# A change to a kernel

A Trainium2 kernel in raw Bass. Each change is traced through the code before it is run; then its result is given, and at the end why.

## The inputs

From the reference program:

~~~python
D_MODEL = 1024
BATCH = 1
SEQ = 512
DEPTH = 1
N_ATTN_HEADS = 8
HEAD_DIM = 64
ATTN_WIDTH = N_ATTN_HEADS * HEAD_DIM
N_CONV_GROUPS = 8
CONV_GROUP_DIM = 64
CONV_WIDTH = N_CONV_GROUPS * CONV_GROUP_DIM
CONV_KSIZE = 3
D_FF = 2816
Q_BLOCK = 128
N_SUBLAYERS = 3
N_MOD = 3
EPS = 1e-6
FFN_RES_WEIGHT = 0.5
MIX_IN_WIDTH = 3 * CONV_WIDTH + 3 * ATTN_WIDTH + 2 * D_MODEL
CHUNK = 64
PLE_DIM = 256
GMLP_GROUPS = 8
GMLP_GROUP_DIM = 128
GMLP_WIDTH = GMLP_GROUPS * GMLP_GROUP_DIM
GMLP_BLOCK = 128
FOX_HEADS = 16
FOX_HEAD_DIM = 64
FOX_WIDTH = FOX_HEADS * FOX_HEAD_DIM
CONV_WIDTH_2 = 3
N_BRANCH = 2
IN_COLS = 2 * GMLP_WIDTH + 3 * FOX_WIDTH + FOX_HEADS + N_BRANCH * D_MODEL
_drawn_inputs = setup_inputs
def setup_inputs(seed=0):
    out = dict(first_inputs(seed))
    for name, value in second_inputs(seed + 1).items():
        if name != "x":
            out[name + "_2"] = value
    return out
def setup_inputs(seed=0):
    import zlib
    import numpy as np
    out = dict(_drawn_inputs(seed))
    spreads = {}
    factors = {'norm1_g': 8.0,
     'norm2_g': 6.278,
     'b_merge': 8.0,
     'norm3_g': 45.82,
     'norm_mix_g_2': 4.313,
     'gmlp_ln_g_2': 8.0,
     'gmlp_ln_b_2': 8.0,
     'norm_ffn_g_2': 12.215,
     'conv_b_2': 12.459,
     'norm_ple_g_2': 200.0,
     'norm_final_g_2': 22.534,
     'gmlp_b_s_2': 3.014,
     'p_2': 8.0,
     'w_ple_2': 8.0,
     'w_ple_gate_2': 8.0}
    for name, (base, spread) in spreads.items():
        noise = np.random.default_rng([zlib.crc32(name.encode()), seed]).standard_normal(out[name].shape)
        drawn = base * np.exp(spread * noise) if base else spread * noise
        out[name] = __import__('jax').numpy.asarray(drawn.astype(out[name].dtype))
    for name, factor in factors.items():
        out[name] = (out[name] * factor).astype(out[name].dtype)
    return out
~~~

## The kernel

This version passes the check below. Parts that the changes do not touch are left out, as marked.

~~~python
from contextlib import ExitStack
import numpy as np
import concourse.bass as bass
import concourse.mybir as mybir
F32 = mybir.dt.float32
F32R = mybir.dt.float32r
BF16 = mybir.dt.bfloat16
OP = mybir.AluOpType
FN = mybir.ActivationFunctionType
AX = mybir.AxisListType
D = 1024
S = 512
FF = 2816
KD = D // 128
# ... lines 15 to 27 left out
SHIFT1, SCALE1, GATE1, SHIFT2, SCALE2, GATE2, SHIFT3, SCALE3, GATE3 = range(9)
MOD_ORDER = [SCALE1, SHIFT1, GATE1, SCALE2, SHIFT2, GATE2, SCALE3, SHIFT3, GATE3]
# ... lines 30 to 39 left out
class Queue:
# ... lines 41 to 45 left out
    def after(self, *tokens):
        need = {}
        for t in _flat(list(tokens)):
            need[t[0]] = max(need.get(t[0], 0), t[1])
        for source, value in need.items():
            if self.seen.get(source, 0) < value:
                self.engine.wait_ge(source.sem, value)
                self.seen[source] = value
        return self.engine
    def count(self, instruction):
        instruction.then_inc(self.sem, 1)
        self.n += 1
        return (self, self.n)
class Slot:
    def __init__(self, nc, name):
        self.sem = nc.alloc_semaphore(name)
        self.n = 0
    def move(self, queue, out, in_, *tokens):
        queue.after(*tokens).dma_start(out, in_).then_inc(self.sem, 16)
        self.n += 16
        return (self, self.n)
class Ring:
    def __init__(self, nc, name, n, dma=False, free=None):
        self.n = n
        self.at = 0
        self.free = [free] * n
        self.held = [None] * n
        self.slots = [Slot(nc, f"{name}{i}") for i in range(n)] if dma else None
# ... lines 74 to 79 left out
class Split:
    def __init__(self, hi, lo, n, read=None):
        self.hi, self.lo = hi, lo
        self.ready = [None] * n
# ... lines 84 to 86 left out
class Weights:
    NRAW, NSPLIT, AHEAD, EXTRA = 4, 4, 3, 2
    def __init__(self, k, order):
        self.k, self.order = k, order
        self.slots = [Slot(k.nc, f"w{i}") for i in range(self.NRAW)]
        n = len(order)
        self.loaded = [None] * n
        self.ready = [None] * n
        self.used = [None] * n
        self.next_load = self.next_split = self.at = 0
        self.lows = []
    def load(self):
# ... lines 99 to 104 left out
        free = self.ready[c - self.NRAW] if c >= self.NRAW else None
        self.loaded[c] = self.slots[i].move(self.k.sync, self.k.WRAW[:, i, :width], ap, free)
    def split(self, lows=None, load=True):
# ... lines 108 to 111 left out
        free = None
# ... lines 113 to 119 left out
        t = k.act.count(k.act.after(self.loaded[c], free).activation(hi, raw, FN.Copy))
        lows = lows or k.dve
        def low():
            self.ready[c] = lows.count(lows.after(self.loaded[c], t, free).tensor_tensor(
                lo, raw, hi.bitcast(F32), OP.subtract))
            if load:
                self.load()
        self.lows.append(low)
    def finish(self):
        lows, self.lows = self.lows, []
        for f in lows:
            f()
    def get(self, tag, ahead=None):
        c = self.at
        assert self.order[c][0] == tag, (self.order[c][0], tag)
        self.at += 1
        last = min(c + (self.AHEAD if ahead is None else ahead), len(self.order) - 1)
        while self.next_split <= last:
            if self.loaded[self.next_split] is None:
                self.finish()
            self.split()
        if self.ready[c] is None:
            self.finish()
        return c
    def prepare(self, n, lows=None, load=True):
        while self.next_split < min(self.at + n, len(self.order)):
            if self.loaded[self.next_split] is None:
                self.finish()
            self.split(lows, load)
        self.finish()
# ... lines 150 to 173 left out
    k.free[b] = list(tokens)
# ... lines 175 to 181 left out
def defer(k, *fs):
    step(k)
    k.W.finish()
# ... lines 185 to 190 left out
def feature_chunk(k, tag, src, n, evac, base=0):
    c = k.W.get(tag)
    b = take_bank(k)
    k.pe.after(k.W.ready[c], k.free[b])
    wh, wl = k.W.parts(c)
    for i in range(n):
        assert src.ready[base + i] is not None
        k.pe.after(src.ready[base + i])
# ... lines 199 to 202 left out
    k.W.used[c] = src.read = t
    run_hook(k)
    defer(k, lambda: evac(b, t))
def feature_group(k, tags, src, n, evacs, order=None):
    cs = [k.W.get(tag, ahead=3 - i) for i, tag in enumerate(tags)]
    banks = [take_bank(k) for _ in tags]
    parts = [k.W.parts(c) for c in cs]
    tokens = []
    for a, i in order or [(a, i) for i in range(n) for a in range(len(tags))]:
        b, (wh, wl) = banks[a], parts[a]
        assert src.ready[i] is not None
        k.pe.after(k.W.ready[cs[a]], k.free[b], src.ready[i])
# ... lines 215 to 219 left out
    for c, t in zip(cs, tokens):
        k.W.used[c] = t
    src.read = tokens[-1]
    defer(k, *[lambda a=a: a[0](a[1], a[2]) for a in zip(evacs, banks, tokens)])
def narrow_chunk(k, tag, src, n, per, evac, m0, ahead=None):
    c = k.W.get(tag, ahead)
    wh, wl = k.W.parts(c)
    todo = []
    for m in range(per):
        b = take_bank(k)
        k.pe.after(k.W.ready[c], k.free[b])
        for i in range(n):
            assert src.ready[i] is not None
            k.pe.after(src.ready[i])
# ... lines 234 to 238 left out
    k.W.used[c] = src.read = t
    defer(k, *[lambda a=a: evac(*a) for a in todo])
def token_chunks(k, tags, src, evac):
    banks = [take_bank(k) for _ in range(4)]
    for q, tag in enumerate(tags):
        c = k.W.get(tag)
        k.pe.after(k.W.ready[c])
        wh, wl = k.W.parts(c)
        tokens = []
        for e in range(2):
            i = 2 * q + e
            k.pe.after(src.ready[i])
# ... lines 251 to 259 left out
        k.W.used[c] = src.read = tokens[-1]
# ... lines 261 to 264 left out
def split_tile(k, dst, i, src, *tokens, lows=None):
    hi, lo = dst.hi[:, i, :], dst.lo[:, i, :]
    t = k.act.count(k.act.after(dst.read, *tokens).activation(hi, src, FN.Copy))
    lows = lows or k.dve
    dst.ready[i] = lows.count(lows.after(t, dst.read, *tokens).tensor_tensor(
        lo, src, hi.bitcast(F32), OP.subtract))
    return dst.ready[i]
def col(k, name, i=0):
    c = COLS[name][0] + i
    return k.COLS[:, c:c + 1]
class Modulation:
    NSLOT = 6
    def __init__(self, k):
        self.k = k
        self.slots = [Slot(k.nc, f"ada{i}") for i in range(self.NSLOT)]
        self.pieces = [(v, m) for m in range(KD) for v in (SCALE1, SHIFT1)] + \
# ... lines 281 to 284 left out
        self.ready = [[None] * KD for _ in range(9)]
        self.next_load = self.at = 0
        self.limit = self.n
    def load(self):
# ... lines 289 to 293 left out
        free = self.added[i - self.NSLOT] if i >= self.NSLOT else None
        self.loaded[i] = self.slots[i % self.NSLOT].move(
            self.k.sync, self.k.ADA[:, i % self.NSLOT, :], self.k.w_ada[v * KD + m], free)
    def step(self):
# ... lines 298 to 302 left out
        piece, mod = k.ADA[:, i % self.NSLOT, :], self.col(v, m)
        t = self.added[i] = k.dve.count(
            k.dve.after(self.loaded[i], k.c_ready).tensor_tensor_reduce(
                piece, piece, k.CB[:, :], 1.0, col(k, "b_ada", v * KD + m), OP.mult, OP.add,
                mod))
        sub, which = v // 3, v % 3
        if which == 1:
            g = col(k, ("norm1_g", "norm2_g", "norm3_g")[sub], m)
# ... lines 311 to 314 left out
        self.ready[v][m] = t
        self.load()
    def col(self, v, m):
        return self.k.MOD[:, v * KD + m:v * KD + m + 1]
def add_square(k, m, src, token, acc=0, scale=1.0, adder=None):
    adder = adder or k.dve
    if m == 0:
        k.sq[acc] = k.act.count(k.act.after(token, k.sq_free[acc]).activation(
            k.SQ[:, acc, :], src, FN.Square, scale=scale))
        return
    i = k.tmp.next()
    t = k.act.count(k.act.after(token, k.tmp.free[i]).activation(
        k.TMP[:, i, :], src, FN.Square, scale=scale))
    if m == KD - 1:
        k.sq_last[acc] = i, t
        return
    k.sq[acc] = k.tmp.free[i] = adder.count(adder.after(t, k.sq[acc]).tensor_tensor(
        k.SQ[:, acc, :], k.SQ[:, acc, :], k.TMP[:, i, :], OP.add))
def column_sums(k, *accs):
    first = True
    k.pe.after(k.small_free)
    for acc in accs:
        i, t = k.sq_last[acc]
        for src, ready in ((k.SQ[:, acc, :], k.sq[acc]), (k.TMP[:, i, :], t)):
            for tb in range(4):
                last = k.pe.after(ready).matmul(
                    k.P[:, 7, 4 * acc + tb:4 * acc + tb + 1], src[:, tb * 128:(tb + 1) * 128],
                    k.ONE[:, 0:1], start=first, stop=True, skip_group_check=True)
                first = False
        k.sq_free[acc] = k.tmp.free[i] = k.pe.count(last)
    return k.sq_free[accs[-1]]
def power(k, out, in_, token):
    return k.pool.count(k.pool.after(token).tensor_tensor(out, in_, k.NEGHALF[:, :], OP.pow))
def spread(k, bank, r, token):
    for tb in range(4):
        last = k.pe.after(token, k.free[bank]).matmul(
            k.P[:, bank, tb * 128:(tb + 1) * 128], r[:, tb:tb + 1].to_broadcast([128, 128]),
            k.IDF[:, :], start=tb == 0, stop=tb == 3, skip_group_check=True)
    return k.pe.count(last)
def inverse_rms(k):
    t = column_sums(k, 0)
    t = k.dve.count(k.dve.after(t, k.v_free).tensor_scalar(
        k.V[:, 0:4], k.P[:, 7, 0:4], 1.0 / D, EPS, OP.mult, OP.add))
    k.small_free = t
    k.r_ready = k.v_free = power(k, k.R[:, 0:4], k.V[:, 0:4], [t, k.r_free])
    return k.r_ready
def row_to_sbuf(k, bank, dst, token, free):
    t = k.act.count(k.act.after(token, free).activation(dst, k.P[:, bank, :], FN.Copy))
    k.free[bank] = t
    return t
def modulated(k, src, src_ready, scale, shift, also=None):
    row = spread(k, 6, k.R, k.r_ready)
    k.r_free = row
    if also:
        also()
    U = k.U
    made = []
    def product(i):
        j = k.tmp.next()
        t = k.dve.count(k.dve.after(row, src_ready[i], k.tmp.free[j],
                                    k.mods.ready[scale][i]).scalar_tensor_tensor(
            k.TMP[:, j, :], src[:, i, :], k.mods.col(scale, i), k.P[:, 6, :], OP.mult, OP.mult))
        th = k.act.count(k.act.after(t, k.mods.ready[shift][i], U.read).activation(
            U.hi[:, i, :], k.TMP[:, j, :], FN.Identity, bias=k.mods.col(shift, i)))
        made.append((j, t, th))
    def rest(i):
        j, t, th = made[i]
        U.ready[i] = k.tmp.free[j] = k.dve.count(k.dve.after(t, th, U.read).scalar_tensor_tensor(
            U.lo[:, i, :], k.TMP[:, j, :], k.mods.col(shift, i), U.hi[:, i, :].bitcast(F32),
            OP.add, OP.subtract))
    product(0)
    for i in range(KD):
        if i + 1 < KD:
            product(i + 1)
        rest(i)
    k.free[6] = made[-1][1]
def scaled_split(k, m, src, gain, token):
    U = k.U
    hi, lo = U.hi[:, m, :], U.lo[:, m, :]
    t = k.act.count(k.act.after(token, U.read).activation(hi, src, FN.Copy, scale=gain))
    U.ready[m] = k.dve.count(k.dve.after(t, token, U.read).scalar_tensor_tensor(
        lo, src, gain, hi.bitcast(F32), OP.mult, OP.subtract))
    return [t, U.ready[m]]
def store_tmp(k, i, out, token):
    t = k.tmp.slots[i].move(k.sync, out, k.TMP[:, i, :], token)
    k.tmp.free[i] = t
    return t
def load_tmp(k, in_, token):
    i = k.tmp.next()
    return i, k.tmp.slots[i].move(k.sync, k.TMP[:, i, :], in_, token, k.tmp.free[i])
def load_ring(k, ring, tensor, in_, *tokens):
    i = ring.next()
    return i, ring.slots[i].move(k.sync, tensor[:, i, :], in_, ring.free[i], *tokens)
def feed_forward(k, name, pair_evacs, down_evac, group=3, back=0, tick=None, last=None,
                 order=None):
    for p, (f0, nf) in enumerate(PARTS):
        todo = []
        for f in range(f0, f0 + nf):
            eg, eu = pair_evacs(f, f - f0)
            todo += [((name, "gate", f), eg), ((name, "up", f), eu)]
        if p == 0 and group:
            feature_group(k, [t for t, _ in todo[:group]], k.U, KD, [e for _, e in todo[:group]],
# ... lines 417 to 422 stand in the diff
        for tag, evac in todo:
            feature_chunk(k, tag, k.U, KD, evac)
            if tick:
                tick()
        flush(k)
        todo = [((name, "down", p, m), lambda b, t, m=m: down_evac(p, m, b, t))
                for m in range(KD)]
        if p == 2 and last:
            last()
        if back:
            feature_group(k, [t for t, _ in todo[:back]], k.A, nf, [e for _, e in todo[:back]])
        for tag, evac in todo[back:]:
            feature_chunk(k, tag, k.A, nf, evac)
            if tick:
                tick()
        flush(k)
def swiglu_evacs(k):
    def evacs(f, slot):
        state = {}
        def gate(b, t):
            s = state["s"] = k.sil.next()
            t = k.act.count(k.act.after(t, k.sil.free[s]).activation(
                k.SIL[:, s, :], k.P[:, b, :], FN.Silu))
            give_bank(k, b, t)
            state["silu"] = t
        def up(b, t):
            s = state["s"]
            t = k.dve.count(k.dve.after(t, state["silu"]).tensor_tensor(
                k.SIL[:, s, :], k.P[:, b, :], k.SIL[:, s, :], OP.mult))
            give_bank(k, b, t)
            k.sil.free[s] = split_tile(k, k.A, slot, k.SIL[:, s, :], t)
        return gate, up
    return evacs
def weight_order(a):
    order = []
    def add(tag, ap, width=1024):
        order.append((tag, ap, width))
    def ffn(name, gu, down):
        for p, (f0, nf) in enumerate(PARTS):
            for f in range(f0, f0 + nf):
                add((name, "gate", f), gu[f])
                add((name, "up", f), gu[NF + f])
            for m in range(KD):
                add((name, "down", p, m), down[m][:, f0 * 128:(f0 + nf) * 128], nf * 128)
    ffn("ffn1", a["w_gu1"], a["w_down1"])
    add(("ple", 0), a["w_ple"][0])
    for q in range(4):
        add(("mix v", q), a["w_mix_v"][q])
    mix = a["w_mix"]
    for m in range(KD):
        add(("mix ga", m), mix[20 + m])
    add(("mix q", 0), mix[12])
    add(("mix k", 0), mix[16])
    for item in mixer_fillers():
        kind, m = item
        if kind == "cb":
            add(("mix cb", m), mix[m])
        elif kind == "cc":
            add(("mix cc", m), mix[4 + m])
        elif kind == "cx":
            add(("mix cx", m), mix[8 + m])
        elif kind == "gb":
            add(("mix gb", m), mix[28 + m])
        elif kind == "q":
            add(("mix q", m), mix[12 + m])
        elif kind == "k":
            add(("mix k", m), mix[16 + m])
        else:
            add(("mix conv out", m), a["w_conv_out"][m])
    for m in range(4):
        add(("mix attn out", m), a["w_attn_out"][m])
    for m in range(KD):
        add(("mix out", m), a["w_out1"][m])
    add(("ple", 1), a["w_ple"][1])
    ffn("ffn2", a["w_gu2"], a["w_down2"])
    for h in range(2):
        for q in range(4):
            add(("fox v", h, q), a["w_in_v"][4 * h + q])
        if h == 0:
            add(("fox f",), a["w_in_f"])
# ... lines 503 to 536 left out
def place(k):
# ... lines 538 to 563 left out
    k.R = put("R", [128, 16], F32)
# ... lines 565 to 578 left out
    k.TMP = put("TMP", [128, 4, S], F32)
    k.H = put("H", [128, KD, S], F32)
# ... lines 581 to 593 left out
    return put
def constants(k):
    pool, dve = k.pool, k.dve
    def select(out, in_, op, fill, base, cols, cm, *tokens):
        return pool.count(pool.after(*tokens).affine_select(
            out=out, in_=in_, compare_op=op, fill=fill, base=base, pattern=[[cols, 128]],
            channel_multiplier=cm))
    e = pool.engine
    pool.count(e.memset(k.ONE[:, :], 1.0))
    pool.count(e.memset(k.NEGHALF[:, :], -0.5))
    pool.count(e.memset(k.NONE[:, :], -1.0))
    pool.count(e.memset(k.IDF[:, :], 1.0))
    pool.count(e.memset(k.TMP[:, 1, 0:128], 0.0))
    t = pool.count(e.memset(k.V[:, :], 1.0))
    k.ones = t
    k.idf = select(k.IDF[:, :], k.IDF[:, :], OP.is_equal, 0.0, 0, 1, -1, t)
    k.ntri = select(k.NTRI[:, :], k.NONE[:, :], OP.is_ge, 0.0, 0, -1, 1, t)
    m1 = select(k.TMP[:, 0, 0:128], k.TMP[:, 1, 0:128], OP.is_gt, FAR, 0, 1, -1, t)
    m2 = select(k.TMP[:, 2, 0:128], k.TMP[:, 1, 0:128], OP.is_ge, FAR, 0, -1, 1, t)
    c = dve.count(dve.after(k.idf).tensor_copy(k.IDB[:, :], k.IDF[:, :]))
    dve.count(dve.after(m1).tensor_copy(k.MASK1[:, :], k.TMP[:, 0, 0:128]))
    c = dve.count(dve.after(m2).tensor_copy(k.MASK2[:, :], k.TMP[:, 2, 0:128]))
    k.tmp.free[0] = k.tmp.free[1] = k.tmp.free[2] = c
    dve.count(dve.after(k.ntri).tensor_copy(k.NTRIR[:, :], k.NTRI[:, :]))
    k.consts = dve.count(dve.engine.tensor_copy(k.NONER[:, :], k.NONE[:, :]))
def program(nc, a, out, dump=None):
    k = K()
    k.nc = nc
    k.pe = Queue(nc, nc.tensor, "pe")
    k.act = Queue(nc, nc.scalar, "act")
    k.dve = Queue(nc, nc.vector, "dve")
    k.pool = Queue(nc, nc.gpsimd, "pool")
    k.sync = Queue(nc, nc.sync, "sync")
    k.a = a
    k.w_ada = a["w_ada"]
    k.dump = dump
    place(k)
    k.P = nc.alloc_psum_tensor("P", [128, 8, 512], F32)
    k.banks, k.bank_at, k.busy, k.free = [0, 1, 2, 3, 4, 5], 0, set(), [None] * 8
    k.pending, k.hooks = [], []
    k.rr_read = None
    k.small_free = k.v_free = k.r_free = None
    k.sq, k.sq_free, k.sq_last = [None, None], [None, None], [None, None]
    k.tmp = Ring(nc, "tmp", 4, dma=True)
    k.W = Weights(k, weight_order(a))
    k.stores = []
    k.scratch = {n: nc.dram_tensor("scratch_" + n, (KD, 128, S), F32, kind="Internal").ap()
                 for n in ("ple", "h", "gb1", "gb2", "ga2", "zu2")}
    k.nc_row = nc.dram_tensor("scratch_nc", (16, S), F32, kind="Internal").ap()
    k.kept = {}
    k.stop = STOP
    k.mods = Modulation(k)
    first_feed_forward(k)
    if k.stop == 1:
        return finish_debug(k, out)
    mixer(k)
    if k.stop == 2:
        return finish_debug(k, out)
    second_feed_forward(k)
    if k.stop == 3:
        return finish_debug(k, out)
    fox(k)
    if k.stop == 4:
        return finish_debug(k, out)
    third_feed_forward(k)
    last_layer(k, out)
def finish_debug(k, out):
    flush(k)
    s = Slot(k.nc, "dbg")
    t = s.move(k.sync, out.rearrange("(m p) t -> p m t", p=128), k.H[:, :, :], k.h_ready)
    k.sync.after(t)
def first_feed_forward(k):
    nc, a, act, dve, pe, mods = k.nc, k.a, k.act, k.dve, k.pe, k.mods
    put = phase(k, k.arena)
    AH, AL = put("AH1", [128, 8, S], F32R), put("AL1", [128, 8, S], F32R)
    k.A = Split(AH, AL, 8)
    k.SIL = put("SIL1", [128, 2, S], F32)
    k.ADA = put("ADA", [128, Modulation.NSLOT, D], F32)
    k.CB = put("CB", [128, D], F32)
    k.WXH, k.WXL = put("WXH", [128, 2, D], F32R), put("WXL", [128, 2, D], F32R)
# ... lines 674 to 684 stand in the diff
            k.W.load()
        else:
            mods.load()
            mods.load()
    c0 = COLS["c"][0]
    t = act.count(act.after(k.cols_ready).activation(
        k.CA[:, :], k.COLS[:, c0:c0 + KD], FN.Silu))
    constants(k)
    for m in range(KD):
        last = pe.after(t, k.idf).matmul(
            k.P[:, m // 4, (m % 4) * 128:(m % 4 + 1) * 128],
# ... lines 696 to 725 stand in the diff
    mods.limit = mods.n
    for i in range(Modulation.NSLOT):
        mods.load()
    g = COLS["final_g"][0]
    n = COLS["norm_mix_g"][0]
    k.fgm = dve.count(dve.after(k.cols_ready).tensor_tensor(
        k.FGM[:, :], k.COLS[:, g:g + KD], k.COLS[:, n:n + KD], OP.mult))
    at = {item: i for i, item in enumerate(arrivals)}
    order = sorted([(c, m) for c in range(6) for m in range(KD)],
                   key=lambda x: (max(at["w", x[0]], at["m", x[1]]), x))
    PT = put("PT1", [128, 2, S], F32)
    def last_part():
        load_embedding_input(k, "p1", PT, k.A)()
    k.h_ready = list(xs)
    def down(p, m, b, t):
        h = k.H[:, m, :]
        t = dve.count(dve.after(t, k.h_ready[m], mods.ready[GATE1][m]).scalar_tensor_tensor(
            h, k.P[:, b, :], mods.col(GATE1, m), h, OP.mult, OP.add))
        give_bank(k, b, t)
        k.h_ready[m] = t
        if p == 2:
            add_square(k, m, h, t)
            k.kept["h", m] = Slot(nc, f"h{m}").move(k.sync, k.scratch["h"][m], h, t)
    feed_forward(k, "ffn1", swiglu_evacs(k), down, group=6, tick=mods.step, last=last_part,
                 order=order)
    assert mods.at == mods.n
def embedding(k, q):
    c = k.W.get(("ple", q))
    wh, wl = k.W.parts(c)
    todo = list(range(4))
    def evac(m, b, t):
        i = k.tmp.next()
        t = k.act.count(k.act.after(t, k.tmp.free[i]).activation(k.TMP[:, i, :], k.P[:, b, :],
                                                                FN.Copy))
        give_bank(k, b, t)
        k.kept["ple", m] = store_tmp(k, i, k.scratch["ple"][m], t)
    def tiles(n):
        for _ in range(n):
            m = todo.pop(0)
            b = take_bank(k)
            k.pe.after(k.W.ready[c], k.free[b], k.EP.ready)
            for i in range(2):
                cut = slice((m * 2 + i) * 128, (m * 2 + i + 1) * 128)
                last = mm3(k, k.P[:, b, :], (wh[:, cut], wl[:, cut]),
                           (k.EP.hi[:, i, :], k.EP.lo[:, i, :]), i == 0, i == 1)
            t = k.W.used[c] = k.EP.read = k.pe.count(last)
            k.pending.append(lambda m=m, b=b, t=t: evac(4 * q + m, b, t))
    return tiles
def norm_with_embedding(k, q):
    tiles = embedding(k, q)
    tiles(2)
    inverse_rms(k)
    tiles(1)
    flush(k)
    k.W.prepare(3)
    return lambda: tiles(1)
def load_embedding_input(k, name, PT, A):
    t = Slot(k.nc, name).move(k.sync, PT[:, :, :], k.a["p"], A.read)
    k.EP = Split(A.hi[:, 6:8, :], A.lo[:, 6:8, :], 2, A.read)
    def split():
        for i in range(2):
            split_tile(k, k.EP, i, PT[:, i, :], t, lows=k.pool)
    return split
def mixer(k):
    nc, a, act, dve, pe, mods = k.nc, k.a, k.act, k.dve, k.pe, k.mods
    modulated(k, k.H, k.h_ready, SCALE2, SHIFT2, norm_with_embedding(k, 0))
    h_gone = [k.kept["h", m] for m in range(KD)] + [k.U.ready[KD - 1]]
    arena_free = [k.EP.read, k.U.ready[KD - 1]]
    put = phase(k, k.h_at)
    GA = put("GA", [128, KD, S], F32)
    O = Split(put("OH", [128, 4, S], F32R), put("OL", [128, 4, S], F32R), 4)
    C = Split(put("CH", [128, 4, S], F32R), put("CL", [128, 4, S], F32R), 4, arena_free)
    VH, VL = put("VH", [128, 4, 512], F32R), put("VL", [128, 4, 512], F32R)
    V3 = put("V3", [128, 512], F32)
    QK = [Split(put(n + "H", [128, 2, S], F32R), put(n + "L", [128, 2, S], F32R), 2)
          for n in ("Q", "K")]
    T3 = [put(n + "3", [128, 2, 128], F32) for n in ("Q", "K")]
    T = put("T", [128, 1280], F32)
    SH, SL = put("SH", [128, 1280], F32R), put("SL", [128, 1280], F32R)
    CV = put("CV", [128, S + 2], F32)
    CX = put("CX", [128, S], F32)
    v_ready = [None] * 4
    def v_evac(tb, b, t):
        src, hi = k.P[:, b, :], VH[:, tb, :]
        th = act.count(act.after(t, arena_free).activation(hi, src, FN.Copy))
        if tb == 3:
            th = act.count(act.after(t, arena_free).activation(V3[:, :], src, FN.Copy))
# ... lines 813 to 817 left out
    def gb_evac(m, b, t):
        i = k.tmp.next()
        t = act.count(act.after(t, k.tmp.free[i]).activation(
            k.TMP[:, i, :], k.P[:, b, :], FN.Copy))
# ... lines 822 to 824 left out
    def ga_evac(m, b, t):
        t = act.count(act.after(t, h_gone).activation(
            GA[:, m, :], k.P[:, b, :], FN.Sigmoid, bias=col(k, "b_merge", m)))
# ... lines 828 to 833 left out
    def qk_evac(which, p, b, t):
        src, s = k.P[:, b, :], p % 2
        scale = 0.125 if which == 0 else 1.0
        X = QK[which]
        free = [head_read[2 * p - 4], head_read[2 * p - 3]] if p >= 2 else arena_free
        th = act.count(act.after(t, free).activation(X.hi[:, s, :], src, FN.Copy, scale=scale))
        act.count(act.after(t, free).activation(T3[which][:, s, :], src[:, 384:512], FN.Copy,
                                                scale=scale))
        th2 = (act, act.n)
        t = dve.count(dve.after(t, th2, free).scalar_tensor_tensor(
            X.lo[:, s, :], src, scale, X.hi[:, s, :].bitcast(F32), OP.mult, OP.subtract))
# ... lines 845 to 853 left out
    def cx_evac(m, b, t):
        t = act.count(act.after(t, conv["v"], arena_free).activation(CX[:, :], k.P[:, b, :],
                                                                      FN.Copy))
# ... lines 857 to 863 left out
    def cb_evac(m, b, t):
        i = k.tmp.next()
        y = k.TMP[:, i, :]
        ty = act.count(act.after(conv["v"], k.tmp.free[i]).activation(
            y, CV[:, 2:S + 2], FN.Copy, scale=col(k, "conv_w", 8 + m)))
        ty = dve.count(dve.after(ty, conv["v"]).scalar_tensor_tensor(
            y, CV[:, 1:S + 1], col(k, "conv_w", 4 + m), y, OP.mult, OP.add))
        ty = conv["free"] = dve.count(dve.after(ty).scalar_tensor_tensor(
            y, CV[:, 0:S], col(k, "conv_w", m), y, OP.mult, OP.add))
        t = dve.count(dve.after(ty, t).tensor_tensor(y, y, k.P[:, b, :], OP.mult))
        give_bank(k, b, t)
        k.tmp.free[i] = split_tile(k, C, m, y, t)
# ... lines 876 to 897 left out
    for h in range(8):
# ... lines 899 to 919 left out
        t = act.count(act.after(t).activation(T[:, :], T[:, :], FN.Exp, scale=-1.0))
        t = act.count(act.after(t).activation(T[:, :], T[:, :], FN.Ln, bias=1.0))
# ... lines 922 to 924 left out
        t = act.count(act.after(tsp, state["s"]).activation(SH[:, :], T[:, :], FN.Copy))
# ... lines 926 to 946 left out
        th = act.count(act.after(t, tc).activation(SH[:, :], T[:, :], FN.Copy))
# ... lines 948 to 961 left out
        th = act.count(act.after(to, h_gone).activation(hi, k.P[rows, 7, :], FN.Copy))
# ... lines 963 to 965 left out
        O.ready[p] = t
    assert not fillers
    flush(k)
    k.free[7] = state["o"]
    for b in (2, 3, 4):
        k.free[b] = state["z"]
# ... lines 972 to 975 left out
    def merge(m, b, t):
        i, tg = gb_in[m]
        x = k.TMP[:, i, :]
        tg = act.count(act.after(tg).activation(x, x, FN.Sigmoid, bias=col(k, "b_merge", 8 + m)))
# ... lines 980 to 983 left out
        def rest():
            k.tmp.free[i] = split_tile(k, M, m, x, t)
# ... lines 986 to 992 left out
    for m in range(KD):
        k.h_ready[m] = Slot(nc, f"hb{m}").move(k.sync, k.H[:, m, :], k.scratch["h"][m],
                                               ga_ready[m])
    def out(m, b, t):
        h = k.H[:, m, :]
        t = dve.count(dve.after(t, k.h_ready[m]).scalar_tensor_tensor(
            h, k.P[:, b, :], mods.col(GATE2, m), h, OP.mult, OP.add))
        give_bank(k, b, t)
        k.h_ready[m] = t
        add_square(k, m, h, t)
    free = [to, O.read, (act, act.n), (dve, dve.n)]
# ... lines 1004 to 1015 left out
def second_feed_forward(k):
    nc, a, act, dve, pe, mods = k.nc, k.a, k.act, k.dve, k.pe, k.mods
    modulated(k, k.H, k.h_ready, SCALE3, SHIFT3, norm_with_embedding(k, 1))
    def down(p, m, b, t):
        h = k.H[:, m, :]
        t = dve.count(dve.after(t, k.h_ready[m]).scalar_tensor_tensor(
            h, k.P[:, b, :], mods.col(GATE3, m), h, OP.mult, OP.add))
        give_bank(k, b, t)
        k.h_ready[m] = t
        if p == 2:
            k.u_made = scaled_split(k, m, h, k.FGM[:, m:m + 1], t)
            add_square(k, m, h, t)
            add_square(k, m, h, t, acc=1, scale=col(k, "final_g", m))
    feed_forward(k, "ffn2", swiglu_evacs(k), down)
def fox(k):
# ... lines 1031 to 1036 left out
    QK = [Split(put(n + "2H", [128, 2, S], F32R), put(n + "2L", [128, 2, S], F32R), 2)
# ... lines 1038 to 1045 left out
    X = {}
    def row_factors():
# ... lines 1048 to 1052 left out
        t1 = power(k, k.R[:, 0:4], k.V[:, 0:4], [t, k.r_free])
        t = dve.count(dve.after(t1).tensor_tensor(k.V[:, 8:12], k.R[:, 0:4], k.R[:, 0:4],
# ... lines 1055 to 1058 left out
        t = power(k, k.R[:, 8:12], k.V[:, 4:8], t)
        t = k.v_free = dve.count(dve.after(t, t1).tensor_tensor(
            k.R[:, 4:8], k.R[:, 0:4], k.R[:, 8:12], OP.mult))
        X["r"] = t
        X["r1"] = t1
    def residual():
        X["row1"] = spread(k, 6, k.R[:, 0:4], X["r1"])
        for m in range(KD):
            i = k.tmp.next()
            t = dve.count(dve.after(X["row1"], k.h_ready[m], k.tmp.free[i]).scalar_tensor_tensor(
                k.TMP[:, i, :], k.H[:, m, :], col(k, "final_g", m), k.P[:, 6, :],
# ... lines 1070 to 1072 left out
        k.free[6] = t
    def row():
        row = k.r_free = spread(k, 6, k.R[:, 4:8], X["r"])
        X["row"] = row_to_sbuf(k, 6, k.RR[:, :], row, None)
    def v_evac(half, tb, b, t):
        src, hi = k.P[:, b, :], VH[:, tb, half * 512:(half + 1) * 512]
        lo = VL[:, tb, half * 512:(half + 1) * 512]
        r = k.R[:, 4 + tb:5 + tb]
        free = [X["h gone"], ffn_done]
        th = act.count(act.after(t, X["r"], free).activation(hi, src, FN.Copy, scale=r))
        if tb == 3:
            th = act.count(act.after(t, X["r"], free).activation(
                V3[:, half * 512:(half + 1) * 512], src, FN.Copy, scale=r))
# ... lines 1086 to 1092 left out
    def f_evac(b, t):
        i, j = k.tmp.next(), k.tmp.next()
        x, y = k.TMP[:, i, :], k.TMP[:, j, :]
        t = dve.count(dve.after(t, X["row"], k.tmp.free[i]).tensor_tensor(
            x, k.P[:, b, :], k.RR[:, :], OP.mult))
        give_bank(k, b, t)
        t = dve.count(dve.after(t).tensor_scalar(x, x, col(k, "b_f"), -1.0, OP.add, OP.mult))
        t2 = act.count(act.after(t, k.tmp.free[j]).activation(y, x, FN.Abs))
        t2 = act.count(act.after(t2).activation(y, y, FN.Exp, scale=-1.0))
        t2 = act.count(act.after(t2).activation(y, y, FN.Ln, bias=1.0))
# ... lines 1103 to 1105 left out
        k.tmp.free[i] = t
        k.tmp.free[j] = X["nc"] = k.tmp.slots[j].move(k.sync, k.nc_row, y[0:16, :], t)
    k.hooks = [None, row_factors, residual, row]
# ... lines 1109 to 1114 left out
    def qk_evac(which, p, b, t):
        i = k.tmp.next()
        src, s = k.TMP[:, i, :], p % 2
        Y = QK[which]
        free = [head_read[2 * p - 4], head_read[2 * p - 3]] if p >= 2 else \
            [X["h gone"], ffn_done]
        scale = 0.125 if which == 0 else 1.0
        t = dve.count(dve.after(t, X["row"], k.tmp.free[i]).scalar_tensor_tensor(
            src, k.P[:, b, :], scale, k.RR[:, :], OP.mult, OP.mult))
        give_bank(k, b, t)
        th = act.count(act.after(t, free).activation(Y.hi[:, s, :], src, FN.Copy))
        t3 = act.count(act.after(t, free).activation(T3[which][:, s, :], src[:, 0:128],
                                                     FN.Copy))
        t = dve.count(dve.after(t, th, free).tensor_tensor(
            Y.lo[:, s, :], src, Y.hi[:, s, :].bitcast(F32), OP.subtract))
        k.tmp.free[i] = [t, t3]
# ... lines 1131 to 1135 left out
    def raw_evac(kind, m, b, t):
        i = k.tmp.next()
        t = dve.count(dve.after(t, X["row"], k.tmp.free[i]).tensor_tensor(
            k.TMP[:, i, :], k.P[:, b, :], k.RR[:, :], OP.mult))
# ... lines 1140 to 1158 left out
    def load_nc(h, free):
        if h < 16:
            st["nc"] = X["nc slot"].move(k.sync, NC[:, :], k.nc_row[h].partition_broadcast(128),
# ... lines 1162 to 1183 left out
    def soft(h):
# ... lines 1185 to 1187 left out
        for i in (3, 2, 1, 0):
# ... lines 1189 to 1194 left out
            t = act.count(act.after(t).activation(x, x, FN.Exp, scale=-1.0, bias=nm,
# ... lines 1196 to 1202 left out
    def transposes(h):
# ... lines 1204 to 1211 left out
        def split(bank, c0, n, t):
            src = k.P[:, bank, 0:n]
            th = act.count(act.after(t, st["p"]).activation(PH[:, c0:c0 + n], src, FN.Copy))
# ... lines 1215 to 1223 left out
        d3 = act.count(act.after(t1, st["p"]).activation(P3[:, :], k.P[:, 6, 384:512], FN.Copy))
# ... lines 1225 to 1230 left out
    def values(h):
# ... lines 1232 to 1246 left out
        th = act.count(act.after(to, X["h gone"]).activation(hi, k.P[rows, 7, :], FN.Copy))
# ... lines 1248 to 1250 left out
        O.ready[p] = t
# ... lines 1252 to 1255 left out
    X["nc slot"] = Slot(nc, "nc")
# ... lines 1257 to 1268 left out
        k.free[b] = [st["z"], st["z4"]]
    k.free[5] = k.free[6] = st["pt"]
# ... lines 1271 to 1274 left out
    BS = put("BS", [128, 8, 128], F32)
# ... lines 1276 to 1280 left out
    def load(name, out, in_, *tokens):
        return Slot(nc, name).move(k.sync, out, in_, *tokens)
    def last_values():
        values(15)
        k.free[7] = k.small_free = st["o"]
        att = X["att"] = [st["p"], st["t"], head_read[15], (act, act.n), (dve, dve.n)]
        X["ws"] = load("ws", WS[:, :, :], a["w_s"], att)
        X["bs"] = load("bs", BS[:, :, :].rearrange("p a b -> p (a b)"),
                       a["b_s"].partition_broadcast(128), att)
        X["lg"] = load("lg", LG, a["ln_g"].partition_broadcast(128), att)
        X["lb"] = load("lb", LB, a["ln_b"].partition_broadcast(128), att)
        X["zu"] = [load(f"zu{m}", ZU[:, m, :], k.scratch["zu2"][m], att, k.kept["zu", m])
# ... lines 1293 to 1295 left out
    def zv_evac(half, tb, b, t):
        z = ZV[:, tb, half * 512:(half + 1) * 512]
        t = act.count(act.after(t, X["att"]).activation(z, k.P[:, b, :], FN.Gelu_apprx_tanh,
                                                  scale=k.R[:, 4 + tb:5 + tb]))
# ... lines 1300 to 1302 left out
        return (lambda: normalise(0)) if half == 1 and tb == 3 else None
    def normalise(tb):
        if tb == 0:
            ts = [dve.count(dve.after(stats[i]).bn_aggr(MV[:, i, 0:2], ST[:, i, :]))
                  for i in range(4)]
            t = dve.count(dve.after(ts).tensor_scalar(
                MV[:, :, 2:3], MV[:, :, 1:2], EPS, None, OP.add))
            X["rstd"] = pool.count(pool.after(t).tensor_tensor(
                MV[:, :, 3:4], MV[:, :, 2:3], k.NEGHALF[:, :].unsqueeze(2), OP.pow))
        z = ZV[:, tb, :]
        t = dve.count(dve.after(X["rstd"], X["lg"]).scalar_tensor_tensor(
            z, z, MV[:, tb, 0:1], LG, OP.subtract, OP.mult))
        zv_ready[tb] = dve.count(dve.after(t, X["lb"]).scalar_tensor_tensor(
            z, z, MV[:, tb, 3:4], LB, OP.mult, OP.add))
        return (lambda: normalise(tb + 1)) if tb < 3 else None
# ... lines 1318 to 1340 left out
    def mix(g):
# ... lines 1342 to 1348 left out
        def evac():
            x = ZU[:, g, :]
            i = k.tmp.next()
            y = k.TMP[:, i, :]
            bias = BS[:, g, :].unsqueeze(1).to_broadcast([128, 4, 128])
            t1 = dve.count(dve.after(t, bs, k.tmp.free[i]).tensor_tensor(
                y.rearrange("p (n t) -> p n t", n=4),
                k.P[:, b, :].rearrange("p (n t) -> p n t", n=4), bias, OP.add))
            give_bank(k, b, t1)
            t1 = dve.count(dve.after(t1, zu[g]).tensor_tensor(y, y, x, OP.mult))
            k.tmp.free[i] = split_tile(k, G, g, y, t1)
# ... lines 1360 to 1363 left out
        free = zv_ready if m >= 4 else None
# ... lines 1365 to 1388 left out
        gring.free[i] = split_tile(k, M, m, x, t)
# ... lines 1390 to 1398 left out
    k.H = k.put("X", [128, KD, S], F32, at=x_at)
    k.arena = x_at + KD * S * 4
    for m in range(KD):
        k.h_ready[m] = Slot(nc, f"xb{m}").move(k.sync, k.H[:, m, :], k.scratch["h"][m],
                                               X["mixed"], k.kept["x", m])
    def out(m, b, t):
        x = k.H[:, m, :]
        t = dve.count(dve.after(t, k.h_ready[m]).tensor_tensor(x, x, k.P[:, b, :], OP.add))
        give_bank(k, b, t)
        k.h_ready[m] = [t, scaled_split(k, m, x, col(k, "norm_ffn_g", m), t)]
        add_square(k, m, x, t)
# ... lines 1410 to 1413 left out
def row_hooks(k):
    def sums():
        inverse_rms(k)
    def row():
        k.r_free = spread(k, 6, k.R, k.r_ready)
        k.row = row_to_sbuf(k, 6, k.RR[:, :], k.r_free, k.rr_read)
    k.hooks = [sums, row]
def third_feed_forward(k):
# ... lines 1422 to 1431 left out
        zr.free[i] = dve.count(dve.after(k.arena_free).memset(ZP[:, i, 0:2], 0.0))
    row_hooks(k)
    def conv(f, b, t):
        i, j = zr.next(), yr.next()
        y = Y[:, j, :]
        t = k.rr_read = dve.count(dve.after(t, k.row, zr.free[i]).tensor_tensor(
            ZP[:, i, 2:S + 2], k.P[:, b, :], k.RR[:, :], OP.mult))
        give_bank(k, b, t)
        t1 = act.count(act.after(t, yr.free[j]).activation(
            y, ZP[:, i, 2:S + 2], FN.Identity, scale=col(k, "conv_w_2", 2 * 2 * NF + f),
            bias=col(k, "conv_b_2", f)))
        def taps():
            t2 = dve.count(dve.after(t1, t).scalar_tensor_tensor(
                y, ZP[:, i, 1:S + 1], col(k, "conv_w_2", 2 * NF + f), y, OP.mult, OP.add))
            t2 = dve.count(dve.after(t2).scalar_tensor_tensor(
                y, ZP[:, i, 0:S], col(k, "conv_w_2", f), y, OP.mult, OP.add))
# ... lines 1448 to 1450 left out
    def evacs(f, slot):
# ... lines 1452 to 1462 left out
        def both(taps):
# ... lines 1464 to 1468 left out
            def parts():
                yr.free[j] = split_tile(k, k.A, slot, y, t, lows=k.pool)
            return parts
        return gate, up
    def down(p, m, b, t):
        x = k.H[:, m, :]
# ... lines 1475 to 1477 left out
        if p == 2:
            k.h_ready[m] = [t, scaled_split(k, m, x, col(k, "norm_ple_g", m), t)]
            add_square(k, m, x, t)
    feed_forward(k, "ffn3", evacs, down, group=0, back=2)
def last_layer(k, out):
# ... lines 1483 to 1491 left out
    def gate(m, b, t):
        i, tp = ple[m]
        j = er.next()
        e, x = E[:, j, :], k.H[:, m, :]
        t = k.rr_read = dve.count(dve.after(t, k.row, er.free[j]).tensor_tensor(
# ... lines 1497 to 1499 left out
        t = k.tmp.free[i] = dve.count(dve.after(t, tp).tensor_tensor(e, e, k.TMP[:, i, :],
# ... lines 1501 to 1503 left out
        add_square(k, m, x, t)
# ... lines 1505 to 1511 left out
    row = spread(k, 6, k.R, k.r_ready)
    for m in range(KD):
        j = er.next()
        t = dve.count(dve.after(row, k.h_ready[m], er.free[j]).scalar_tensor_tensor(
            E[:, j, :], k.H[:, m, :], col(k, "norm_final_g", m), k.P[:, 6, :],
            OP.mult, OP.mult))
        er.free[j] = Slot(nc, f"out{m}").move(k.sync, out[m * 128:(m + 1) * 128, :],
# ... lines 1519 to 1521 left out
def layout(v):
# ... lines 1523 to 1539 left out
    for name, (c, n) in COLS.items():
# ... lines 1541 to 1543 left out
        key = {"norm_mix_g": "norm_mix_g_2", "norm_ffn_g": "norm_ffn_g_2",
               "norm_ple_g": "norm_ple_g_2", "norm_final_g": "norm_final_g_2"}.get(name, name)
# ... lines 1546 to 1592 left out
~~~

## The check

Each version is built for the chip and then run in the instruction-level simulator with its race detector on. The run must end, and the outputs must be finite and agree with the reference within bounds. A version can fail by a data race, a semaphore race, a deadlock, NaN or inf, wrong values, a read of memory that it has not written, or a refusal by the build. The simulator fills memory that was never written with NaN and refuses most reads of bytes that still belong to an earlier tile.

## Change 1, to the kernel above

~~~diff
--- before.py
+++ after.py
@@ -417,6 +417,7 @@
                           order)
             todo = todo[group:]
             if order:
+                k.W.prepare(2)
                 flush(k)
             if tick:
                 tick()
@@ -674,11 +675,11 @@
     k.sil = Ring(nc, "sil", 2)
     k.cols_ready = Slot(nc, "cols").move(k.sync, k.COLS[:, :], a["cols"])
     xs = []
-    for q in range(2):
-        xs += [Slot(nc, f"x{q}").move(k.sync, k.H[:, 4 * q:4 * q + 4, :],
-                                      a["x"][:, 4 * q:4 * q + 4, :])] * 4
-    arrivals = [("w", 0), ("w", 1), ("m", 0), ("w", 2), ("m", 1), ("w", 3), ("m", 2), ("m", 3),
-                ("w", 4), ("m", 4), ("m", 5), ("w", 5), ("m", 6), ("m", 7)]
+    for q in range(4):
+        xs += [Slot(nc, f"x{q}").move(k.sync, k.H[:, 2 * q:2 * q + 2, :],
+                                      a["x"][:, 2 * q:2 * q + 2, :])] * 2
+    arrivals = [("m", 0), ("w", 0), ("w", 1), ("m", 1), ("w", 2), ("m", 2), ("w", 3), ("m", 3),
+                ("w", 4), ("m", 4), ("m", 5), ("m", 6), ("m", 7), ("w", 5)]
     mods.limit = 2 * KD
     for kind, _ in arrivals[:7]:
         if kind == "w":
@@ -696,30 +697,35 @@
             k.CA[:, m:m + 1].to_broadcast([128, 128]), k.IDF[:, :], start=m % 4 == 0,
             stop=m % 4 == 3, skip_group_check=True)
     t = pe.count(last)
-    k.c_ready = k.free[0] = k.free[1] = act.count(act.after(t).activation(
-        k.CB[:, :].rearrange("p (a b) -> p a b", a=2), k.P[:, 0:2, :], FN.Copy))
-    for m in range(KD):
-        add_square(k, m, k.H[:, m, :], xs[m], adder=k.pool)
+    k.c_ready = k.free[0] = k.free[1] = dve.count(dve.after(t).tensor_copy(
+        k.CB[:, :].rearrange("p (a b) -> p a b", a=2), k.P[:, 0:2, :]))
+    for m in range(KD):
+        add_square(k, m, k.H[:, m, :], xs[m])
     inverse_rms(k)
-    row = spread(k, 6, k.R, k.r_ready)
-    k.r_free = row
+    row = k.r_free = spread(k, 6, k.R, k.r_ready)
     U = k.U
-    def tile(m):
+    normal = {}
+    def normalise(m):
         i = k.tmp.next()
+        t = k.free[6] = dve.count(dve.after(row, xs[m], k.tmp.free[i]).tensor_tensor(
+            k.TMP[:, i, :], k.H[:, m, :], k.P[:, 6, :], OP.mult))
+        normal[m] = i, t
+    def modulate(m):
+        i, t = normal[m]
         x = k.TMP[:, i, :]
-        t = dve.count(dve.after(row, xs[m], k.tmp.free[i],
-                                mods.ready[SCALE1][m]).scalar_tensor_tensor(
-            x, k.H[:, m, :], mods.col(SCALE1, m), k.P[:, 6, :], OP.mult, OP.mult))
-        k.free[6] = t
-        t = act.count(act.after(t, mods.ready[SHIFT1][m]).activation(
-            x, x, FN.Identity, bias=mods.col(SHIFT1, m)))
+        t = act.count(act.after(t, mods.ready[SCALE1][m], mods.ready[SHIFT1][m]).activation(
+            x, x, FN.Identity, scale=mods.col(SCALE1, m), bias=mods.col(SHIFT1, m)))
         k.tmp.free[i] = split_tile(k, U, m, x, t, lows=k.pool)
-    for m in range(KD):
-        k.W.prepare({0: 2, 1: 3, 2: 4, 3: 4, 4: 5, 5: 5}.get(m, 6), lows=k.pool, load=False)
+    k.W.prepare(2, load=False)
+    normalise(0)
+    for m in range(KD):
+        if m + 1 < KD:
+            normalise(m + 1)
         mods.step()
         mods.step()
-        tile(m)
-        if ("w", m + 4) in arrivals[8:]:
+        k.W.prepare(min(m + 2, 5), lows=k.pool, load=False)
+        modulate(m)
+        if m == 0:
             k.W.load()
     for i in range(Weights.NRAW):
         k.W.load()
~~~

### Trace

1. The hunks in order.
- H1, `feed_forward`: adds `k.W.prepare(2)` between the grouped matmuls and `flush(k)` when `order` is given (only ffn1). Touches split slots, ACT and DVE.
- H2a: loads `k.H` in four quarters with slots x0..x3, `* 2` each.
- H2b: new `arrivals`; ("w", 5) moves to the end, ("m", 0) to the front.
- H3a: the copy of PSUM banks 0-1 into `k.CB` moves from ACT to DVE.
- H3b: `add_square` in the prologue adds on DVE instead of Pool.
- H3c: `tile` is split into `normalise` (DVE, bank 6 into TMP) and `modulate` (ACT with `scale=` and `bias=` columns).
- H3d: `prepare(2, load=False)` comes before the loop, then `prepare(min(m + 2, 5), ...)` inside it, where it used to reach 6. `W.load()` runs only at m == 0.

2. H2a. q = 0..3 fills H tiles 0-1, 2-3, 4-5, 6-7, and `xs` has 4 * 2 = 8 tokens, so `xs[m]` names the quarter holding tile m. Each quarter has its own semaphore, each reaching 16. `add_square` waits on `xs[m]`, and `normalise` waits on `xs[m]`. `down` starts from `list(xs)`. This closes.

3. H2b. `arrivals[:7]` is m0, w0, w1, m1, w2, m2, w3: four weight loads for four raw slots and 3 * 2 = 6 modulation loads for `NSLOT = 6`. Both counts match the old prefix. The order key needs ("w", 0..5) and ("m", 0..7), and all 14 entries are present. ("w", 5) now has index 13, so every pair (5, m) has key 13. Those eight pairs are the last 8 of 48; before them come (0..4, 7) with key 12.

4. H3a. The DVE copy reads banks 0 and 1 after `t`, the PE token of the last matmul; fp32 PSUM to SBUF is legal for VectorE. `k.c_ready` and both bank tokens name the DVE count, so later PE writers of banks 0 and 1 wait on it. `mods.step` waits on `k.c_ready` before reading CB. Closed.

5. H3b. m = 0 writes SQ on ACT; m = 1..6 write a TMP slot and DVE adds after `t` and `k.sq[acc]`. The add stores its own token in both `k.sq[acc]` and `k.tmp.free[i]`. m = 7 leaves the tile in `sq_last`, and `column_sums` frees it with the PE token. The in-place chain on DVE carries a wait on its own semaphore each time. Closed.

6. H3c. Could a TMP slot be overwritten while `modulate` still needs it? The ring has 4 slots. `normalise(m + 1)` takes the slot last used by tile m - 3, whose `modulate(m - 3)` has already set `k.tmp.free` to the Pool token of its split. At m = 3, `normalise(4)` reuses tile 0's slot, and `modulate(0)` has run. The last trip makes no `normalise(8)`. Tile m + 1 is in another slot.
ACT waits on t, `mods.ready[SCALE1][m]` and `mods.ready[SHIFT1][m]`; the two `mods.step()` calls of trip m handle pieces (SCALE1, m) and (SHIFT1, m), so both tokens exist. [P, 1] scale and bias operands are legal on ScalarE. Pool's low part reads TMP and U only, both SBUF. Bank 6 is read by DVE after `row`, and `k.free[6]` holds the last such read. Closed.

7. H3d, weight loads. Before the loop, splits 0 and 1 are made and `ready[0]`, `ready[1]` are set. At m == 0 `W.load()` takes c = 4 with free `ready[0]`. `prepare` gives 2 at m = 0, 3 at m = 1, 4 at m = 2, 5 at m = 3, and stays 5 through m = 7. Chunk 4 is split at m = 3, already loaded. After the loop, four loads take c = 5, 6, 7, 8 with free `ready[1..4]`, all set. The raw ring is consistent.

8. H3d, splits. Does anything split chunk 5 before it is multiplied? During the prologue `self.at` is 0, so `self.next_split < min(self.at + n, ...)` with n = 5 stops at `next_split = 5`: chunks 0..4 are split. The old maximum of 6 covered chunk 5.
ffn1 still passes `group=6`. `feature_group` calls `k.W.get(tag, ahead=3 - i)`:
- c = 0: last = 0 + 3 = 3.
- c = 3: last = 3 + 0 = 3.
- c = 4: last = 4 - 1 = 3.
- c = 5: last = 5 - 2 = 3.
`while self.next_split <= last` is 5 <= 3, false each time. For c = 5 `if self.ready[c] is None: self.finish()` runs, but `prepare` ends in `self.finish()`, so `lows` is empty. `ready[5]` stays None and `get` returns 5.

9. Consequence on PE. `k.pe.after(k.W.ready[cs[a]], k.free[b], src.ready[i])` gets None for a = 5. None is the initial value of many tokens passed to `after`, so it adds no wait. `feature_group` asserts only `src.ready[i]`. PE then reads the hi and lo parts of chunk 5 with no wait on their producer.

10. Who writes those bytes? The new `k.W.prepare(2)` in H1 runs after `feature_group`, with `self.at = 6`: it splits while `next_split < 8`, so chunks 5, 6 and 7. Split 5 writes hi on ACT after `self.loaded[c]` and `free`, and lo on DVE. The lines that choose `free` and the slot are left out. Whatever `free` is, it could at most hold the write after an earlier user; `ready[5]` was None when the PE waits were issued, so PE waits for neither write. The pair PE-read and ACT/DVE-write is thus unordered in the direction the data needs.

11. Does the read meet unwritten bytes, or the writes first? On ACT, split 5 follows only tile 7's activations; the evacuations come later, in `flush`. w5's DMA sits on sync behind the last modulation loads, near m7's. `U.ready[7]` needs m7's two DVE steps, two ACT ops and a Pool subtract, and PE then has chunks 0..4 at m = 7 before its first chunk 5 matmul. If split 5 has no wait on PE, hi and lo of chunk 5 are probably written by then, so plain timing would likely give right values, but nothing enforces it. That is a data race. If the writes came late instead, PE would read never-written split slots.

12. H1 otherwise. Splits 6 and 7 reuse slots of the group; `used[c]` is assigned for all six before `prepare`, so a token is available to the left-out `free` lines. Raw loads following the splits use `ready[c - 4]`, which are set by then.

13. Weighing. The missing split of chunk 5 before `feature_group` is certain from printed lines: `prepare` caps at 5 while `get` with ahead -2 does not split. It is met as an unordered PE read against the ACT and DVE writes of chunk 5's split slot, with a never-written read as the second form should PE arrive first. The forecast is a data race on the split weights of chunk 5 in the first grouped matmuls.

Verdict before the run: it fails with a data race (chance of passing: 5 in 100).

### Result

The version failed with a data race.

~~~text
RaceCondition: Single-core race (core 0)
READ(WXH_83) without proper synchronization with prior op WRITE(WXH_83) which is Activation instruction #31, but this READ is only synchronized with Activation instructions through #30.
Prior Instruction I-525 : ACT Activation wait:S[w1]>=32 out=[dt.float32r@WXH_83_set+1024:[[2048, 128], [1, 1024]]] in=[dt.float32@WRAW_51_set+1024:[[4096, 128], [1, 1024]], 0, 1, 0] func=ActivationFunctionType.Copy  update:S[act]++1
Current Instruction I-500 :  PE Matmult out=[dt.float32@P_set+2560:[[4096, 128], [1, 512]]] in=[dt.float32r@UH_49_set:[[4096, 128], [1, 512]], dt.float32r@WXH_83_set+1024:[[2048, 128], [1, 128]]] start_tensor_calc=True stop_tensor_calc=False tile_size=(128, 128) tile_position=(0, 0) 
~~~

## Trying a fix

Steps 8 to 10 found it: I-500 on PE reads chunk 5's slot, WXH_83_set+1024, while I-525, ACT instruction #31 behind w1>=32, is its later split. The repair must set `ready[5]` before the group, after its load is issued: just behind the post-loop loads.

~~~diff
--- before.py
+++ after.py
@@ -730,4 +730,5 @@
     for i in range(Weights.NRAW):
         k.W.load()
+    k.W.prepare(6)
     mods.limit = mods.n
     for i in range(Modulation.NSLOT):
~~~

Chunk 5 is loaded by the first post-loop load, so `prepare(6)` splits exactly it and PE gets a real `ready[5]`. Its default `load=True` issues chunk 9 after `ready[5]`, restoring four raw loads ahead; the later `prepare(2)` splits only 6 and 7. The order of sync, ACT and DVE shows no cycle. What remains is a fault that the race hid, likely in the left-out slot choice for chunks 6 and 7. Chance of passing: 88 in 100.

The patched version passed the check.

The run confirms that splitting chunk 5 before the group closes the fault, and the check found no second one behind it; the patched version was not run on a chip. It is a cure and keeps the rest of the change. It puts the low part on DVE, and chunk 9's load, which waits on `ready[5]`, now stands in the sync queue ahead of the six `mods.load()` calls. The doubt about the slots of chunks 6 and 7 rested on left-out lines.

## Why change 1 failed

The deciding rule comes from the code: `after` issues no wait for a token that is still None, so a producer has to be issued before its consumer's waits. Before the change the prologue's `prepare` table reached 6, which set chunk 5's token ahead of the group. The Trainium skill's architecture page says engines synchronize only through semaphores and calls unsynchronized access a real hazard. On a chip too, PE could therefore read bytes of the slot that the split of chunk 5 has not yet written (not run).

The trace in hindsight. The forecast was right. Steps 8 and 9 decided it, and step 10 correctly placed the late split in the added `k.W.prepare(2)`. Steps 10 to 12 rested partly on the left-out slot and `free` lines. The result helps with two doubts: the message shows only the wait `S[w1]>=32` on I-525, and it lists the write as the prior operation, so the write was not held behind this matmul, which fits the guess in step 11 that it comes first. The never-written read in steps 11 and 13 was only a conditional second form; the `k.W.prepare(6)` of the patched version removes it too.

To carry over. When a change moves or caps work done ahead of a grouped consumer, list the producer token of every item in the group at the moment its waits are issued, because a token still None silently adds no wait.
